# Issue order of the opening FFN: the Scalar and Vector streams for the first two weight units, the first-token transposes and the two input norms

A Trainium2 kernel in Tile, reviewed for correctness before it was run.

## The reference

~~~python
import math
import jax, jax.numpy as jnp
from jax import lax
import numpy as np
D_MODEL = 1024
BATCH = 1
SEQ = 256
DEPTH = 2
N_MEM = 256
POOL_WIDTH = 256
POOL_GROUPS = 4
POOL_GROUP_DIM = POOL_WIDTH // POOL_GROUPS
POOL_WINDOWS = (2, 4, 8, 16)
DA_HEADS = 4
DA_HEAD_DIM = 64
DA_V_DIM = 2 * DA_HEAD_DIM
DA_WIDTH = DA_HEADS * DA_V_DIM
CA_HEADS = 4
CA_HEAD_DIM = 64
CA_WIDTH = CA_HEADS * CA_HEAD_DIM
IN_SPLITS = (POOL_WIDTH, POOL_WIDTH + DA_WIDTH, POOL_WIDTH + 2 * DA_WIDTH, POOL_WIDTH + 3 * DA_WIDTH)
IN_WIDTH = POOL_WIDTH + 3 * DA_WIDTH + CA_WIDTH
N_BRANCH = 3
D_FF = 2816
ROPE_THETA = 500000.0
ROPE_DIM = DA_HEAD_DIM // 4
Q_BLOCK = 128
NORM_EPS = 1e-6
LAMBDA_STD = 0.1
kernel_name = "hybrid_pool_diffattn_memxattn_macaron_encoder"
def rms_norm(x, g):
    xf = x.astype(jnp.float32)
    xf = xf * lax.rsqrt(jnp.mean(xf * xf, axis=-1, keepdims=True) + NORM_EPS)
    return (xf * g.astype(jnp.float32)).astype(x.dtype)
def swiglu(h, w_up, w_down):
    a, b = jnp.split(h @ w_up, 2, axis=-1)
    return (jax.nn.silu(a) * b) @ w_down
def rope_tables(positions):
    inv = ROPE_THETA ** (-jnp.arange(0, ROPE_DIM, 2, dtype=jnp.float32) / ROPE_DIM)
    ang = positions.astype(jnp.float32)[..., None] * inv
    return jnp.cos(ang), jnp.sin(ang)
def apply_partial_rope(x, cos, sin):
    half = ROPE_DIM // 2
    x1, x2, xp = x[..., :half], x[..., half:ROPE_DIM], x[..., ROPE_DIM:]
    c = cos[:, :, None, None, :].astype(x.dtype)
    s = sin[:, :, None, None, :].astype(x.dtype)
    return jnp.concatenate([x1 * c - x2 * s, x2 * c + x1 * s, xp], axis=-1)
def multiscale_pool(u, w_group, scale):
    B, S, _ = u.shape
    uf = u.astype(jnp.float32)
    csum = jnp.concatenate([jnp.zeros_like(uf[:, :1]), jnp.cumsum(uf, axis=1)], axis=1)
    pos = jnp.arange(S)
    outs = []
    for gi, w in enumerate(POOL_WINDOWS):
        lo = jnp.clip(pos - w // 2, 0, S)
        hi = jnp.clip(pos + w // 2, 0, S)
        sl = slice(gi * POOL_GROUP_DIM, (gi + 1) * POOL_GROUP_DIM)
        cg = csum[:, :, sl]
        cnt = (hi - lo).astype(jnp.float32)[None, :, None]
        outs.append((cg[:, hi] - cg[:, lo]) / cnt - uf[:, :, sl])
    pooled = jnp.stack(outs, axis=2).astype(u.dtype)
    mixed = jnp.einsum('bsgc,gcd->bsgd', pooled, w_group)
    return mixed.reshape(B, S, POOL_WIDTH) * scale
def diff_attention(q, k, v, lam):
    B, S = q.shape[:2]
    nblk = S // Q_BLOCK
    qb = q.reshape(B, nblk, Q_BLOCK, DA_HEADS, 2, DA_HEAD_DIM).transpose(1, 0, 2, 3, 4, 5)
    scale = DA_HEAD_DIM ** -0.5
    def block(qi):
        s = jnp.einsum('bqhcd,bkhcd->bhcqk', qi, k, preferred_element_type=jnp.float32) * scale
        p = jax.nn.softmax(s, axis=-1)
        a = p[:, :, 0] - lam * p[:, :, 1]
        return jnp.einsum('bhqk,bkhe->bqhe', a.astype(v.dtype), v)
    o = lax.map(block, qb)
    return o.transpose(1, 0, 2, 3, 4).reshape(B, S, DA_HEADS, DA_V_DIM)
def memory_cross_attention(q, kv):
    B, M, _ = kv.shape
    k, v = jnp.split(kv, 2, axis=-1)
    k = k.reshape(B, M, CA_HEADS, CA_HEAD_DIM)
    v = v.reshape(B, M, CA_HEADS, CA_HEAD_DIM)
    s = jnp.einsum('bshd,bmhd->bhsm', q, k, preferred_element_type=jnp.float32) * (CA_HEAD_DIM ** -0.5)
    p = jax.nn.softmax(s, axis=-1).astype(v.dtype)
    return jnp.einsum('bhsm,bmhd->bshd', p, v)
def setup_inputs(seed: int = 0) -> dict:
    key = jax.random.key(seed)
    ks = jax.random.split(key, 32)
    f32 = jnp.float32
    def nrm(k, shape, fan_in):
        return jax.random.normal(k, shape, f32) * (fan_in ** -0.5)
    def gain(k, shape):
        return 1.0 + 0.05 * jax.random.normal(k, shape, f32)
    L, D = DEPTH, D_MODEL
    return {
        "x": jax.random.normal(ks[0], (BATCH, SEQ, D), f32),
        "mem": jax.random.normal(ks[1], (BATCH, N_MEM, D), f32),
        "positions": jnp.broadcast_to(jnp.arange(SEQ, dtype=jnp.int32), (BATCH, SEQ)),
        "ffn1_pre_g": gain(ks[2], (L, D)),
        "ffn1_w_up": nrm(ks[3], (L, D, 2 * D_FF), D),
        "ffn1_w_down": nrm(ks[4], (L, D_FF, D), D_FF),
        "ffn1_post_g": gain(ks[5], (L, D)),
        "mix_pre_g": gain(ks[6], (L, D)),
        "w_in": nrm(ks[7], (L, D, IN_WIDTH), D),
        "pool_w": nrm(ks[8], (L, POOL_GROUPS, POOL_GROUP_DIM, POOL_GROUP_DIM), POOL_GROUP_DIM),
        "pool_scale": gain(ks[9], (L, POOL_WIDTH)),
        "da_lambda_q1": LAMBDA_STD * jax.random.normal(ks[10], (L, DA_HEAD_DIM), f32),
        "da_lambda_k1": LAMBDA_STD * jax.random.normal(ks[11], (L, DA_HEAD_DIM), f32),
        "da_lambda_q2": LAMBDA_STD * jax.random.normal(ks[12], (L, DA_HEAD_DIM), f32),
        "da_lambda_k2": LAMBDA_STD * jax.random.normal(ks[13], (L, DA_HEAD_DIM), f32),
        "da_subln_g": gain(ks[14], (L, DA_V_DIM)),
        "mem_norm_g": gain(ks[15], (L, D)),
        "w_mem_kv": nrm(ks[16], (L, D, 2 * CA_WIDTH), D),
        "w_gate": nrm(ks[17], (L, D, N_BRANCH * D), D),
        "b_gate": 0.01 * jax.random.normal(ks[18], (L, N_BRANCH * D), f32),
        "w_br_pool": nrm(ks[19], (L, POOL_WIDTH, D), POOL_WIDTH),
        "w_br_da": nrm(ks[20], (L, DA_WIDTH, D), DA_WIDTH),
        "w_br_ca": nrm(ks[21], (L, CA_WIDTH, D), CA_WIDTH),
        "w_out": nrm(ks[22], (L, D, D), D),
        "mix_post_g": gain(ks[23], (L, D)),
        "ffn2_pre_g": gain(ks[24], (L, D)),
        "ffn2_w_up": nrm(ks[25], (L, D, 2 * D_FF), D),
        "ffn2_w_down": nrm(ks[26], (L, D_FF, D), D_FF),
        "ffn2_post_g": gain(ks[27], (L, D)),
    }
def reference(x, mem, positions, ffn1_pre_g, ffn1_w_up, ffn1_w_down, ffn1_post_g,
              mix_pre_g, w_in, pool_w, pool_scale, da_lambda_q1, da_lambda_k1,
              da_lambda_q2, da_lambda_k2, da_subln_g, mem_norm_g, w_mem_kv,
              w_gate, b_gate, w_br_pool, w_br_da, w_br_ca, w_out, mix_post_g,
              ffn2_pre_g, ffn2_w_up, ffn2_w_down, ffn2_post_g):
    B, S, _ = x.shape
    cos, sin = rope_tables(positions)
    f32 = jnp.float32
    for l in range(DEPTH):
        lam_init = 0.8 - 0.6 * math.exp(-0.3 * l)
        h = rms_norm(x, ffn1_pre_g[l])
        x = x + 0.5 * rms_norm(swiglu(h, ffn1_w_up[l], ffn1_w_down[l]), ffn1_post_g[l])
        h = rms_norm(x, mix_pre_g[l])
        u_pool, q_da, k_da, v_da, q_ca = jnp.split(h @ w_in[l], IN_SPLITS, axis=-1)
        y_pool = multiscale_pool(u_pool, pool_w[l], pool_scale[l])
        q = apply_partial_rope(q_da.reshape(B, S, DA_HEADS, 2, DA_HEAD_DIM), cos, sin)
        k = apply_partial_rope(k_da.reshape(B, S, DA_HEADS, 2, DA_HEAD_DIM), cos, sin)
        v = v_da.reshape(B, S, DA_HEADS, DA_V_DIM)
        lam = (jnp.exp(jnp.sum(da_lambda_q1[l].astype(f32) * da_lambda_k1[l].astype(f32)))
               - jnp.exp(jnp.sum(da_lambda_q2[l].astype(f32) * da_lambda_k2[l].astype(f32)))
               + lam_init)
        o = diff_attention(q, k, v, lam)
        y_da = (rms_norm(o, da_subln_g[l]) * (1.0 - lam_init)).reshape(B, S, DA_WIDTH)
        kv = rms_norm(mem, mem_norm_g[l]) @ w_mem_kv[l]
        y_ca = memory_cross_attention(q_ca.reshape(B, S, CA_HEADS, CA_HEAD_DIM), kv).reshape(B, S, CA_WIDTH)
        g_pool, g_da, g_ca = jnp.split(jax.nn.sigmoid(h @ w_gate[l] + b_gate[l]), N_BRANCH, axis=-1)
        merged = (g_pool * (y_pool @ w_br_pool[l])
                  + g_da * (y_da @ w_br_da[l])
                  + g_ca * (y_ca @ w_br_ca[l]))
        x = x + rms_norm(merged @ w_out[l], mix_post_g[l])
        h = rms_norm(x, ffn2_pre_g[l])
        x = x + 0.5 * rms_norm(swiglu(h, ffn2_w_up[l], ffn2_w_down[l]), ffn2_post_g[l])
    return x
_drawn_inputs = setup_inputs
def setup_inputs(seed=0):
    import zlib
    import numpy as np
    out = dict(_drawn_inputs(seed))
    spreads = {}
    factors = {}
    for name, (base, spread) in spreads.items():
        noise = np.random.default_rng([zlib.crc32(name.encode()), seed]).standard_normal(out[name].shape)
        drawn = base * np.exp(spread * noise) if base else spread * noise
        out[name] = __import__('jax').numpy.asarray(drawn.astype(out[name].dtype))
    for name, factor in factors.items():
        out[name] = (out[name] * factor).astype(out[name].dtype)
    return out
~~~

## The kernel before

This version passed the check below.

~~~python
import math
from contextlib import ExitStack
import concourse.bass as bass
import concourse.tile as tile
from concourse import mybir
from concourse.masks import make_identity
from concourse._compat import with_exitstack
F32 = mybir.dt.float32
F32R = mybir.dt.float32r
BF16 = mybir.dt.bfloat16
I32 = mybir.dt.int32
AF = mybir.ActivationFunctionType
ALU = mybir.AluOpType
AX = mybir.AxisListType
P = 128
D = 1024
KT = D // P
S = 256
DEPTH = 2
D_FF = 2816
NUP = D_FF // P
NPR = NUP // 2
EPS = 1e-6
MAGIC = 12582912.0
TURN = 6.283185
HEADS = 4
QSCALE = 64 ** -0.5
WARM = (6, 3, 6)
T_FIRST = 14
FINE = 5
T_DOWN = 26
T_UP = 36
T_ROPE = 13
T_DA = (275, 298, 341, 356)
T_PV = (282, 306, 349, 371)
T_LN = (321, 392)
T_CA = (412, 438)
T_CAV = (432, 442)
N_CST = 2 * S + 16 + 80
@with_exitstack
def encoder_kernel(ctx, tc, x_d, mem_d, pos_d, w_d, gains_d, cols_d, lamv_d, poolw_d, cst_d, out_d):
    nc = tc.nc
    PSUM = bass.MemoryType.PSUM
    const = ctx.enter_context(tc.tile_pool(name="const", bufs=1))
    rawp = ctx.enter_context(tc.tile_pool(name="rawp", bufs=3))
    wts = ctx.enter_context(tc.tile_pool(name="wts", bufs=5))
    xts = ctx.enter_context(tc.tile_pool(name="xts", bufs=2))
    hids = ctx.enter_context(tc.tile_pool(name="hids", bufs=12))
    mixp = ctx.enter_context(tc.tile_pool(name="mixp", bufs=1))
    s4 = ctx.enter_context(tc.tile_pool(name="s4", bufs=2))
    s2 = ctx.enter_context(tc.tile_pool(name="s2", bufs=5))
    gbp = ctx.enter_context(tc.tile_pool(name="gbp", bufs=2))
    small = ctx.enter_context(tc.tile_pool(name="small", bufs=8))
    accp = ctx.enter_context(tc.tile_pool(name="accp", bufs=4, space=PSUM))
    mmp = ctx.enter_context(tc.tile_pool(name="mmp", bufs=2, space=PSUM))
    def acc_bank():
        return accp.tile([P, 512], F32, name="acc")
    def ma_bank():
        return mmp.tile([P, 512], F32, name="ma")
    def mb_bank():
        return mmp.tile([P, 512], F32, name="mb")
    def t2(shape=(P, 512), dt=F32):
        return s2.tile(list(shape), dt, name="s2")
    def sm(n):
        return small.tile([P, n], F32, name="sm")
    x = [const.tile([P, D], F32, name=f"x{c}") for c in range(2)]
    def load_x(c):
        for b in range(2):
            fs = slice(b * 512, (b + 1) * 512)
            nc.sync.dma_start(out=x[c][:, fs], in_=x_d[c * P:(c + 1) * P, fs])
    def gain(row):
        g = gbp.tile([P, D], F32, name="gain")
        nc.sync.dma_start(out=g, in_=gains_d[row].partition_broadcast(P))
        return g
    nxt = [0, 0]
    first_low, first_high = [], []
    first_x = {}
    raws = []
    fine = [0]
    def load_unit(parts=1):
        raw = rawp.tile([P, 2048], F32, name="raw")
        n = 2048 // parts
        for i in range(parts):
            nc.sync.dma_start(out=raw[:, i * n:(i + 1) * n], in_=w_d[nxt[0]][:, i * n:(i + 1) * n])
        nxt[0] += 1
        raws.append(raw)
    def next_unit():
        parts = 4 if fine[0] > 0 else 2
        fine[0] -= 1
        if not raws:
            load_unit()
        raw = raws.pop(0)
        h = wts.tile([P, 2048], F32R, name="wh")
        l = wts.tile([P, 2048], F32R, name="wl")
        n = 2048 // parts
        for s in range(parts):
            cs = slice(s * n, (s + 1) * n)
            high = nc.scalar.copy(out=h[:, cs], in_=raw[:, cs])
            low = nc.vector.tensor_tensor(out=l[:, cs], in0=raw[:, cs], in1=h.bitcast(F32)[:, cs], op=ALU.subtract)
            if nxt[1] == 0:
                first_low.append(low)
                first_high.append(high)
        nxt[1] += 1
        return h, l
    mhalf = const.tile([P, 4], F32, name="mhalf")
    nc.gpsimd.memset(mhalf, -0.5)
    ident = const.tile([P, P], F32, name="ident")
    make_identity(nc, ident)
    def issue_after(late, early):
        for i in late:
            tc.add_manual_dep(i.ins, early.ins.name, mybir.DependencyInfo(mybir.DependencyClass.NoSync, mybir.DependencyReason.DATA),
                              reason="issue order")
    def in_order(ins):
        for early, late in zip(ins, ins[1:]):
            issue_after([late], early)
    def rsqrt(v, n, r=None):
        r = sm(n) if r is None else r
        nc.gpsimd.tensor_tensor(out=r, in0=v, in1=mhalf[:, :n], op=ALU.pow)
        return r
    def rstd_of(halves, fold=1.0, between=None, into=None, behind=None):
        s = sm(2)
        for i, h in enumerate(halves):
            junk = small.tile([P, 512], BF16, name="junk", bufs=2)
            sq = nc.scalar.activation(out=junk, in_=h, func=AF.Square, scale=fold / 32.0, accum_out=s[:, i:i + 1])
            if behind:
                issue_after([sq], behind)
        v = sm(1)
        var = nc.vector.tensor_scalar(out=v, in0=s[:, 0:1], scalar1=s[:, 1:2], scalar2=fold * fold * EPS, op0=ALU.add, op1=ALU.add)
        if between:
            between(var)
        return rsqrt(v, 1, into)
    def split(ps, h, l):
        high = nc.scalar.copy(out=h, in_=ps)
        return high, nc.vector.tensor_tensor(out=l, in0=ps, in1=h.bitcast(F32), op=ALU.subtract)
    def halves(t):
        return [t[:, 0:512], t[:, 512:1024]]
    def xt_pair():
        t = xts.tile([P, 2, 2, KT, P], F32R, name="xhl")
        return t[:, 0], t[:, 1], t.rearrange("p s c k t -> p (s c) k t")
    def first_tokens(c, xx, behind):
        tps = []
        for b in range(2):
            ps = mb_bank()
            for k in range(4):
                i = 4 * b + k
                tps.append(nc.tensor.transpose(out=ps[:, k * P:(k + 1) * P], in_=x[c][:, i * P:(i + 1) * P], identity=ident))
            ks = slice(4 * b, 4 * b + 4)
            g = colt[:, 3 * DEPTH + 4 * b:3 * DEPTH + 4 * b + 4].unsqueeze(2).broadcast_to([P, 4, P])
            xg = t2((P, 4, P))
            gained = nc.vector.tensor_tensor(out=xg, in0=ps.rearrange("p (k t) -> p k t", t=P), in1=g, op=ALU.mult)
            first_x[c, b] = (gained, *split(xg, xx[0][:, c, ks, :], xx[1][:, c, ks, :]))
            if behind:
                issue_after(tps[-4:], behind.pop(0))
        return tps
    def pre_norm(c, src, g, xx):
        xh, xl, _ = xx
        xn = s4.tile([P, D], F32, name="s4")
        def gained(var):
            for b in range(2):
                fs = slice(b * 512, (b + 1) * 512)
                issue_after([nc.vector.tensor_tensor(out=xn[:, fs], in0=src[b], in1=g[:, fs], op=ALU.mult)], var)
        r = rstd_of(src, 1.0, gained)
        for b in range(2):
            fs = slice(b * 512, (b + 1) * 512)
            nc.vector.tensor_scalar(out=xn[:, fs], in0=xn[:, fs], scalar1=r, scalar2=None, op0=ALU.mult)
        def turn():
            tps = []
            for b in range(2):
                ps = mb_bank()
                for k in range(4):
                    i = 4 * b + k
                    tps.append(nc.tensor.transpose(out=ps[:, k * P:(k + 1) * P], in_=xn[:, i * P:(i + 1) * P], identity=ident))
                pv = ps.rearrange("p (k t) -> p k t", t=P)
                split(pv, xh[:, c, b * 4:b * 4 + 4, :], xl[:, c, b * 4:b * 4 + 4, :])
            return tps
        return turn
    def post_norm(c, banks, g, half_step):
        ts = [t2(), t2()]
        def gained(var):
            for b in range(2):
                nc.vector.tensor_tensor(out=ts[b], in0=banks[b], in1=g[:, b * 512:(b + 1) * 512], op=ALU.mult)
        r = rstd_of(banks, 2.0 if half_step else 1.0, gained)
        for b in range(2):
            fs = slice(b * 512, (b + 1) * 512)
            nc.vector.scalar_tensor_tensor(out=x[c][:, fs], in0=ts[b], scalar=r, in1=x[c][:, fs], op0=ALU.mult, op1=ALU.add)
    def mm3(out, pairs):
        n = 3 * len(pairs)
        done = []
        i = 0
        for (ah, al), (bh, bl) in pairs:
            for lhsT, rhs in ((ah, bh), (ah, bl), (al, bh)):
                done.append(nc.tensor.matmul(out=out, lhsT=lhsT, rhs=rhs, start=(i == 0), stop=(i == n - 1)))
                i += 1
        return done
    def kview(w):
        return w[0].rearrange("p (k m) -> p k m", k=KT), w[1].rearrange("p (k m) -> p k m", k=KT)
    def form_a(out, w, ms, xx):
        wh, wl = kview(w)
        return mm3(out, [((wh[:, k, ms], wl[:, k, ms]), (xx[0][:, :, k, :], xx[1][:, :, k, :])) for k in range(KT)])
    def form_a2(out, w, ms, xx):
        wh, wl = kview(w)
        full, low = out, out[:, 0:S]
        for k in range(KT):
            todo = [(full, wh, xx[2][:, :, k, :]), (low, wl, xx[2][:, 0:2, k, :])]
            if k == KT - 1:
                todo.reverse()
            for o, ww, rhs in todo:
                nc.tensor.matmul(out=o, lhsT=ww[:, k, ms], rhs=rhs, start=(k == 0 and o is full), stop=(k == KT - 1 and o is full))
    def form_b(out, w, c, xx):
        wh, wl = kview(w)
        return mm3(out, [((xx[0][:, c, k, :], xx[1][:, c, k, :]), (wh[:, k, :], wl[:, k, :])) for k in range(KT)])
    def form_b2(out, lo, hi, c, xx):
        pairs = []
        for i, w in enumerate((lo, hi)):
            wh, wl = (t.rearrange("p (k m) -> p k m", k=4) for t in w)
            pairs += [((xx[0][:, c, 4 * i + k, :], xx[1][:, c, 4 * i + k, :]), (wh[:, k, :], wl[:, k, :])) for k in range(4)]
        return mm3(out, pairs)
    def rows_chunk(c, banks, todo, lhs_of, first, last):
        done = []
        for b in range(2):
            fs = slice(b * 512, (b + 1) * 512)
            for (w, kk) in todo:
                wh = w[0].rearrange("p (k m) -> p k m", k=2)
                wl = w[1].rearrange("p (k m) -> p k m", k=2)
                for k in range(2):
                    ah, al = lhs_of(c, kk, k)
                    for i, (a, ww) in enumerate(((ah, wh), (ah, wl), (al, wh))):
                        done.append(nc.tensor.matmul(
                            out=banks[b], lhsT=a, rhs=ww[:, k, fs],
                            start=(kk == first and k == 0 and i == 0),
                            stop=(kk == last and k == 1 and i == 2),
                        ))
        return done
    def tail(banks, todo, lhs_of, first, last, g_post, half_step, finish, between):
        for c in range(2):
            if banks[c] is None:
                banks[c] = [acc_bank(), acc_bank()]
            done = rows_chunk(c, banks[c], todo, lhs_of, first, last)
            if c == 0:
                between()
            if c == 1 and tps:
                issue_after(tps, done[T_DOWN])
            post_norm(c, banks[c], g_post, half_step)
            tps = finish(c)
        return tps
    def ffn(i, xx, late, g_post, finish, ahead, raw_rstd=None):
        fine[0] = FINE
        hid = {}
        acc = [[None, None], [None, None]]
        def hid_pair(p):
            hid[p] = (hids.tile([P, 2, 2, P], F32R, name="hid"), hids.tile([P, 2, 2, P], F32R, name="hid"))
            return hid[p]
        def lhs_of(c, kk, k):
            return hid[kk][0][:, c, k, :], hid[kk][1][:, c, k, :]
        def down(p):
            w = next_unit()
            if p == 0:
                for c in range(2):
                    acc[c] = [acc_bank(), acc_bank()]
            for c in range(2):
                rows_chunk(c, acc[c], [(w, p)], lhs_of, 0, NPR - 1)
        pending = []
        def flush():
            while pending:
                pending.pop(0)()
        def up(p, c, ws):
            ps = ma_bank()
            now = form_b2(ps, ws[0], ws[1], c, xx)
            flush()
            sg = t2((P, 2, P))
            gate, value = (ps[:, 256 * j:256 * j + 256].rearrange("p (u m) -> p u m", u=2) for j in range(2))
            hn = t2((P, 2, P))
            if raw_rstd:
                nc.scalar.activation(out=sg, in_=gate, func=AF.Silu, scale=raw_rstd[c])
                nc.vector.scalar_tensor_tensor(out=hn, in0=value, scalar=raw_rstd[c], in1=sg, op0=ALU.mult, op1=ALU.mult)
            else:
                nc.scalar.activation(out=sg, in_=gate, func=AF.Silu)
                nc.vector.tensor_tensor(out=hn, in0=value, in1=sg, op=ALU.mult)
            def turn():
                tp = mb_bank()
                for u in range(2):
                    nc.tensor.transpose(out=tp[:, u * P:(u + 1) * P], in_=hn[:, u, :], identity=ident)
                tv = tp[:, 0:256].rearrange("p (u t) -> p u t", u=2)
                split(tv, hid[p][0][:, c], hid[p][1][:, c])
            pending.append(turn)
            return now
        def up2(p, u):
            w = next_unit()
            banks = [ma_bank(), mb_bank()]
            for i in range(2):
                form_a2(banks[i], w, slice(i * P, (i + 1) * P), xx)
            flush()
            t = t2()
            for i in range(2):
                half = t[:, i * S:(i + 1) * S]
                nc.scalar.copy(out=half, in_=banks[i][:, S:2 * S])
                nc.vector.tensor_tensor(out=half, in0=banks[i][:, 0:S], in1=half, op=ALU.add)
            nc.scalar.activation(out=t[:, 0:S], in_=t[:, 0:S], func=AF.Silu)
            nc.vector.tensor_tensor(out=t[:, 0:S], in0=t[:, 0:S], in1=t[:, S:2 * S], op=ALU.mult)
            split(t[:, 0:S].rearrange("p (c t) -> p c t", c=2), hid[p][0][:, :, u, :], hid[p][1][:, :, u, :])
        ws = [(next_unit(), next_unit()) for _ in range(1 if raw_rstd else 2)]
        if raw_rstd:
            (ga, ha, la), (gb, hb, lb) = first_x[0, 0], first_x[0, 1]
            (gc, hc, lc), (gd, hd, ld) = first_x[1, 0], first_x[1, 1]
            in_order([ha, first_high[0], hb, *first_high[1:4]])
            in_order([ga, gb, la, first_low[0], lb, *first_low[1:4], gc, gd, lc, ld])
            for c, behind in ((0, first_high[3]), (1, hd)):
                rstd_of(halves(x[c]), 1.0, None, raw_rstd[c], behind)
            ws.append((next_unit(), next_unit()))
        for p in range(2):
            hid_pair(p)
        done = []
        order = [(0, 0), (0, 1), (1, 0), (1, 1)] if i > 0 else [(0, 0), (1, 0), (0, 1), (1, 1)]
        for c, p in order:
            now = up(p, c, ws[p])
            done += now
            if len(done) == (48 if i > 0 else 24):
                issue_after(late, done[T_UP if i > 0 else T_FIRST])
        for p in range(2, NPR):
            hid_pair(p)
            if raw_rstd:
                w2 = (next_unit(), next_unit())
                for c in range(2):
                    up(p, c, w2)
            else:
                for u in range(2):
                    up2(p, u)
            if p - 2 <= NPR - 4:
                down(p - 2)
            if p == 4:
                turns = ahead()
            if p == 6:
                for t in turns:
                    t()
        todo = [(next_unit(), p) for p in range(NPR - 3, NPR)]
        return tail(acc, todo, lhs_of, 0, NPR - 1, g_post, True, finish, flush)
    cst = const.tile([P, N_CST], F32, name="cst")
    colt = const.tile([P, DEPTH * 3 + KT], F32, name="colt")
    rst = const.tile([P, 2], F32, name="rst")
    lamt = const.tile([P, DEPTH * 2], F32, name="lamt")
    lams = const.tile([P, DEPTH * 2], F32, name="lams")
    lamc = const.tile([P, DEPTH], F32, name="lamc")
    gsub = const.tile([P, DEPTH], F32, name="gsub")
    csd = const.tile([P, 2, 16], F32, name="csd")
    snd = const.tile([P, 2, 16], F32, name="snd")
    lam_init = [0.8 - 0.6 * math.exp(-0.3 * l) for l in range(DEPTH)]
    def setup():
        nc.sync.dma_start(out=cst, in_=cst_d)
        lv = t2((P, DEPTH, 2, 2, 64))
        nc.sync.dma_start(out=lv.rearrange("p l i j d -> p (l i j d)"), in_=lamv_d.partition_broadcast(P))
        pos_i = const.tile([P, 2], I32, name="pos_i")
        nc.sync.dma_start(out=pos_i, in_=pos_d)
        prod = t2((P, DEPTH, 2, 64))
        nc.vector.tensor_tensor(out=prod, in0=lv[:, :, :, 0, :], in1=lv[:, :, :, 1, :], op=ALU.mult)
        nc.vector.reduce_sum(out=lams, in_=prod.rearrange("p l i d -> p (l i) d"), axis=AX.X)
        pf = sm(2)
        nc.vector.tensor_copy(out=pf, in_=pos_i)
        inv = cst[:, 2 * S:2 * S + 16].rearrange("p (c f) -> p c f", c=2)
        rc = cst[:, 2 * S + 16:2 * S + 96].rearrange("p (j n) -> p j n", j=5)
        ang = t2((P, 2, 8))
        nc.vector.tensor_tensor(out=ang, in0=inv, in1=pf.unsqueeze(2).broadcast_to([P, 2, 8]), op=ALU.mult)
        angf = ang.rearrange("p c f -> p (c f)")
        pieces = t2((P, 3, 16))
        pb = const.tile([P, 2, 16], BF16, name="pb")
        for i in range(2):
            nc.vector.tensor_copy(out=pb[:, i, :], in_=angf)
            nc.vector.tensor_copy(out=pieces[:, i, :], in_=pb[:, i, :])
            nc.vector.tensor_tensor(out=angf, in0=angf, in1=pieces[:, i, :], op=ALU.subtract)
        nc.vector.tensor_copy(out=pieces[:, 2, :], in_=angf)
        pr = t2((P, 3, 5, 16))
        for i in range(3):
            nc.vector.tensor_tensor(out=pr[:, i], in0=rc, in1=pieces[:, i, :].unsqueeze(1).broadcast_to([P, 5, 16]), op=ALU.mult)
        prf = pr.rearrange("p i j n -> p (i j n)")
        tmp = t2((P, 240))
        def fract(t, tm):
            nc.vector.tensor_scalar(out=tm, in0=t, scalar1=MAGIC, scalar2=None, op0=ALU.add)
            nc.vector.tensor_scalar(out=tm, in0=tm, scalar1=-MAGIC, scalar2=None, op0=ALU.add)
            nc.vector.tensor_tensor(out=t, in0=t, in1=tm, op=ALU.subtract)
        fract(prf, tmp)
        turns = const.tile([P, 32], F32, name="turns")
        nc.vector.reduce_sum(out=turns[:, 0:16], in_=pr.rearrange("p i j n -> p n (i j)"), axis=AX.X)
        fract(turns[:, 0:16], tmp[:, 0:16])
        nc.vector.tensor_scalar(out=turns[:, 16:32], in0=turns[:, 0:16], scalar1=0.25, scalar2=None, op0=ALU.add)
        fract(turns[:, 16:32], tmp[:, 16:32])
        tv = turns.rearrange("p (z c f) -> p z c f", z=2, c=2)
        nc.scalar.activation(out=snd[:, :, 8:16], in_=tv[:, 0], func=AF.Sin, scale=TURN)
        nc.scalar.activation(out=snd[:, :, 0:8], in_=tv[:, 0], func=AF.Sin, scale=-TURN)
        nc.scalar.activation(out=csd[:, :, 0:8], in_=tv[:, 1], func=AF.Sin, scale=TURN)
        nc.vector.tensor_copy(out=csd[:, :, 8:16], in_=csd[:, :, 0:8])
    def preload(func, after):
        t = sm(1)
        i = nc.scalar.activation(out=t, in_=mhalf[:, 0:1], func=func)
        if after is not None:
            issue_after([i], after)
        return i
    def softmax_exp(banks, z):
        mx = sm(4)
        for m, b in enumerate(banks):
            nc.vector.reduce_max(out=mx[:, 2 * m:2 * m + 2], in_=b.rearrange("p (h k) -> p h k", h=2), axis=AX.X)
        nm = sm(4)
        nc.vector.tensor_scalar(out=nm, in0=mx, scalar1=-QSCALE, scalar2=None, op0=ALU.mult)
        es = []
        for m, b in enumerate(banks):
            e = t2((P, 2, S))
            for hh in range(2):
                i = 2 * m + hh
                last_exp[0] = nc.scalar.activation(out=e[:, hh, :], in_=b[:, hh * S:(hh + 1) * S], func=AF.Exp,
                                                   scale=QSCALE, bias=nm[:, i:i + 1], accum_out=z[:, i:i + 1])
            es.append(e)
        return es
    last_exp = [None]
    def lambdas():
        nc.scalar.activation(out=lamt, in_=lams, func=AF.Exp)
        for l in range(DEPTH):
            nc.vector.tensor_scalar(out=lamc[:, l:l + 1], in0=lamt[:, 2 * l:2 * l + 1], scalar1=lamt[:, 2 * l + 1:2 * l + 2],
                                    scalar2=lam_init[l], op0=ALU.subtract, op1=ALU.add)
            g = nc.vector.tensor_scalar(out=gsub[:, l:l + 1], in0=colt[:, l * 3 + 2:l * 3 + 3], scalar1=1.0 - lam_init[l], scalar2=None, op0=ALU.mult)
            issue_after([g], first_low[3])
        nc.vector.tensor_scalar(out=lamc, in0=lamc, scalar1=-1.0, scalar2=None, op0=ALU.mult)
    def transposed(a, ins):
        tp = mb_bank()
        for hh in range(2):
            for kt in range(2):
                i = hh * 2 + kt
                ins.append(nc.tensor.transpose(out=tp[:, i * P:(i + 1) * P], in_=a[:, hh, kt * P:(kt + 1) * P], identity=ident))
        at = t2((P, 2, 2, P))
        nc.scalar.copy(out=at.rearrange("p h k q -> p (h k q)"), in_=tp)
        return at
    def mem_norm(l):
        g = gain(l * 10 + 3)
        mm = xt_pair()
        turns = []
        for c in range(2):
            m = []
            for b in range(2):
                t = hids.tile([P, 512], F32, name="hid")
                nc.sync.dma_start(out=t, in_=mem_d[c * P:(c + 1) * P, b * 512:(b + 1) * 512])
                m.append(t)
            turns.append(pre_norm(c, m, g, mm))
        return mm, turns
    def mix(l, xx, late, mm, finish):
        fine[0] = FINE
        if l == 0:
            lambdas()
        colb = l * 3
        qkT = wts.tile([P, 2, 2, HEADS, P], F32, name="wh")
        qT, kT = qkT[:, 0], qkT[:, 1]
        kv = wts.tile([P, 2048], F32, name="wl")
        v = kv[:, 0:1024].rearrange("p (c m) -> p c m", c=2)
        qc = kv[:, 1024:1536].rearrange("p (t s) -> p t s", t=2)
        kc = kv[:, 1536:2048].rearrange("p (t s) -> p t s", t=2)
        vc = mixp.tile([P, 2, S], F32, name="vc")
        up = mixp.tile([P, 2, S + 16], F32, name="up")
        pooled = mixp.tile([P, 2, S], F32, name="pooled")
        pw = mixp.tile([P, 2, P], F32, name="pw")
        nc.sync.dma_start(out=pw, in_=poolw_d[l])
        ws = [next_unit() for _ in range(4)]
        done, wait = [], []
        for c in range(2):
            qk = s4.tile([P, D], F32, name="s4")
            for p in range(2):
                ps = ma_bank()
                now = form_b2(ps, ws[2 * p], ws[2 * p + 1], c, xx)
                done += now
                if c == 0 and p == 1:
                    issue_after(late, done[T_UP])
                issue_after(wait, now[T_ROPE])
                wait = []
                nc.scalar.copy(out=qk[:, p * 512:(p + 1) * 512], in_=ps)
            g = qk.rearrange("p (g d) -> p g d", d=64)
            a = t2((P, 16, 16))
            b = t2((P, 16, 16))
            nc.vector.tensor_tensor(out=a, in0=g[:, :, 0:16], in1=csd[:, c, :].unsqueeze(1).broadcast_to([P, 16, 16]), op=ALU.mult)
            nc.vector.tensor_tensor(out=b[:, :, 0:8], in0=g[:, :, 8:16], in1=snd[:, c, 0:8].unsqueeze(1).broadcast_to([P, 16, 8]), op=ALU.mult)
            nc.vector.tensor_tensor(out=b[:, :, 8:16], in0=g[:, :, 0:8], in1=snd[:, c, 8:16].unsqueeze(1).broadcast_to([P, 16, 8]), op=ALU.mult)
            nc.vector.tensor_tensor(out=g[:, :, 0:16], in0=a, in1=b, op=ALU.add)
            for dst, off in ((qT, 0), (kT, 512)):
                tp = mb_bank()
                for h in range(HEADS):
                    wait.append(nc.tensor.transpose(out=tp[:, h * P:(h + 1) * P], in_=qk[:, off + h * P:off + (h + 1) * P], identity=ident))
                nc.scalar.copy(out=dst[:, c], in_=tp.rearrange("p (h t) -> p h t", h=HEADS))
        ws = [next_unit() for _ in range(2)]
        fill, placed = [], []
        def place(at):
            placed.append((at, []))
            return placed[-1][1]
        for c in range(2):
            ps = ma_bank()
            now = form_b2(ps, ws[0], ws[1], c, xx)
            fill += now
            issue_after(wait, now[T_ROPE])
            wait = []
            nc.scalar.copy(out=v[:, c, :], in_=ps)
        w = next_unit()
        ps = ma_bank()
        for t in range(2):
            fill += form_a(ps[:, t * S:(t + 1) * S], w, slice(t * P, (t + 1) * P), xx)
        nc.vector.memset(up[:, :, 0:8], 0.0)
        nc.vector.memset(up[:, :, S + 8:S + 16], 0.0)
        nc.scalar.copy(out=up[:, :, 8:S + 8], in_=ps.rearrange("p (t s) -> p t s", t=2))
        w = next_unit()
        ps = ma_bank()
        for t in range(2):
            fill += form_a(ps[:, t * S:(t + 1) * S], w, slice(t * P, (t + 1) * P), xx)
        nc.scalar.copy(out=qc.rearrange("p t s -> p (t s)"), in_=ps)
        w = next_unit()
        ps = ma_bank()
        for t in range(2):
            fill += form_a(ps[:, t * S:(t + 1) * S], w, slice(t * P, (t + 1) * P), mm)
        nc.scalar.copy(out=kc.rearrange("p t s -> p (t s)"), in_=ps)
        w = next_unit()
        ps = ma_bank()
        for c in range(2):
            fill += form_b(ps[:, c * 256:(c + 1) * 256], w, c, mm)
        nc.scalar.copy(out=vc.rearrange("p c m -> p (c m)"), in_=ps)
        yh, yl, _ = xt_pair()
        for c in range(2):
            cs = slice(c * P, (c + 1) * P)
            ob = acc_bank()
            for hp in range(2):
                banks = [acc_bank(), acc_bank()]
                for hh in range(2):
                    for m in range(2):
                        rs = slice(64 * m, 64 * m + 64)
                        nc.tensor.matmul(out=banks[m][:, hh * S:(hh + 1) * S], lhsT=qT[rs, c, 2 * hp + hh, :], rhs=kT[rs, :, 2 * hp + hh, :],
                                         start=True, stop=True)
                z = sm(4)
                e0, e1 = softmax_exp(banks, z)
                r = sm(4)
                nc.vector.reciprocal(out=r, in_=z)
                nr = sm(2)
                nc.vector.tensor_scalar(out=nr, in0=r[:, 2:4], scalar1=lamc[:, l:l + 1], scalar2=None, op0=ALU.mult)
                for hh in range(2):
                    nc.vector.tensor_scalar(out=e0[:, hh, :], in0=e0[:, hh, :], scalar1=r[:, hh:hh + 1], scalar2=None, op0=ALU.mult)
                    nc.vector.scalar_tensor_tensor(out=e0[:, hh, :], in0=e1[:, hh, :], scalar=nr[:, hh:hh + 1], in1=e0[:, hh, :],
                                                   op0=ALU.mult, op1=ALU.add)
                at = transposed(e0, place(T_DA[2 * c + hp]))
                pv = place(T_PV[2 * c + hp])
                for hh in range(2):
                    h = 2 * hp + hh
                    for kt in range(2):
                        pv.append(nc.tensor.matmul(out=ob[:, h * P:(h + 1) * P], lhsT=at[:, hh, kt, :], rhs=v[:, kt, h * P:(h + 1) * P],
                                                   start=(kt == 0), stop=(kt == 1)))
            ss = sm(4)
            for h in range(HEADS):
                junk = small.tile([P, 512], BF16, name="junk", bufs=2)
                nc.scalar.activation(out=junk[:, 0:P], in_=ob[:, h * P:(h + 1) * P], func=AF.Square, scale=P ** -0.5, accum_out=ss[:, h:h + 1])
            vv = sm(4)
            nc.vector.tensor_scalar(out=vv, in0=ss, scalar1=EPS, scalar2=None, op0=ALU.add)
            r = rsqrt(vv, 4)
            on = t2((P, HEADS, P))
            nc.vector.tensor_tensor(out=on, in0=ob.rearrange("p (h e) -> p h e", h=HEADS), in1=r.unsqueeze(2).broadcast_to([P, HEADS, P]), op=ALU.mult)
            tp = mb_bank()
            ln = place(T_LN[c])
            for h in range(HEADS):
                ln.append(nc.tensor.transpose(out=tp[:, h * P:(h + 1) * P], in_=on[:, h, :], identity=ident))
            tv = tp.rearrange("p (h q) -> p h q", h=HEADS)
            nc.scalar.activation(out=yh[:, c, 2:6, :], in_=tv, func=AF.Copy, scale=gsub[:, l:l + 1])
            nc.vector.scalar_tensor_tensor(out=yl[:, c, 2:6, :], in0=tv, scalar=gsub[:, l:l + 1], in1=yh.bitcast(F32)[:, c, 2:6, :],
                                           op0=ALU.mult, op1=ALU.subtract)
        for c in range(2):
            cs = slice(c * P, (c + 1) * P)
            banks = [acc_bank(), acc_bank()]
            for t in range(2):
                for m in range(2):
                    rs = slice(64 * m, 64 * m + 64)
                    nc.tensor.matmul(out=banks[m][:, t * S:(t + 1) * S], lhsT=qc[rs, t, cs], rhs=kc[rs, t, :], start=True, stop=True)
            z = sm(4)
            es = softmax_exp(banks, z)
            r = sm(4)
            nc.vector.reciprocal(out=r, in_=z)
            yb = acc_bank()
            for m in range(2):
                for t in range(2):
                    i = 2 * m + t
                    nc.vector.tensor_scalar(out=es[m][:, t, :], in0=es[m][:, t, :], scalar1=r[:, i:i + 1], scalar2=None, op0=ALU.mult)
                pt = transposed(es[m], place(T_CA[c]))
                pv = place(T_CAV[c])
                for t in range(2):
                    hs = slice((2 * t + m) * 64, (2 * t + m) * 64 + 64)
                    for kt in range(2):
                        pv.append(nc.tensor.matmul(out=yb[64 * m:64 * m + 64, t * P:(t + 1) * P], lhsT=vc[:, kt, hs], rhs=pt[:, t, kt, :],
                                                   start=(kt == 0), stop=(kt == 1)))
            split(yb[:, 0:256].rearrange("p (t q) -> p t q", t=2), yh[:, c, 6:8, :], yl[:, c, 6:8, :])
        rcnt = cst[:, 0:2 * S].rearrange("p (t s) -> p t s", t=2)
        W = S + 16
        pa = s4.tile([P, 2, W], F32, name="s4")
        pb = s4.tile([P, 2, W], F32, name="s4")
        nc.vector.tensor_tensor(out=pa[:, :, 1:W], in0=up[:, :, 0:W - 1], in1=up[:, :, 1:W], op=ALU.add)
        lo, hi = slice(0, 64), slice(64, 128)
        cen = slice(8, 8 + S)
        nc.vector.tensor_tensor(out=pooled[lo, 0, :], in0=pa[lo, 0, cen], in1=rcnt[lo, 0, :], op=ALU.mult)
        nc.vector.tensor_tensor(out=pb[:, :, 2:W - 1], in0=pa[:, :, 1:W - 2], in1=pa[:, :, 3:W], op=ALU.add)
        nc.vector.tensor_tensor(out=pooled[hi, 0, :], in0=pb[hi, 0, cen], in1=rcnt[hi, 0, :], op=ALU.mult)
        nc.vector.tensor_tensor(out=pa[:, 1, 4:W - 3], in0=pb[:, 1, 2:W - 5], in1=pb[:, 1, 6:W - 1], op=ALU.add)
        nc.vector.tensor_tensor(out=pooled[lo, 1, :], in0=pa[lo, 1, cen], in1=rcnt[lo, 1, :], op=ALU.mult)
        nc.vector.tensor_tensor(out=pb[hi, 1, 8:W - 7], in0=pa[hi, 1, 4:W - 11], in1=pa[hi, 1, 12:W - 3], op=ALU.add)
        nc.vector.tensor_tensor(out=pooled[hi, 1, :], in0=pb[hi, 1, cen], in1=rcnt[hi, 1, :], op=ALU.mult)
        nc.vector.tensor_tensor(out=pooled, in0=pooled, in1=up[:, :, cen], op=ALU.subtract)
        ps = mb_bank()
        for t in range(2):
            nc.tensor.matmul(out=ps[:, t * S:(t + 1) * S], lhsT=pw[:, t, :], rhs=pooled[:, t, :], start=True, stop=True)
        for t in range(2):
            sc = colt[:, colb + t:colb + t + 1]
            pv = ps[:, t * S:(t + 1) * S].rearrange("p (c s) -> p c s", c=2)
            nc.scalar.activation(out=yh[:, :, t, :], in_=pv, func=AF.Copy, scale=sc)
            nc.vector.scalar_tensor_tensor(out=yl[:, :, t, :], in0=pv, scalar=sc, in1=yh.bitcast(F32)[:, :, t, :],
                                           op0=ALU.mult, op1=ALU.subtract)
        gates = {}
        for br in range(3):
            bias = gain(l * 10 + 7 + br)
            for b in range(2):
                lo, hi = next_unit(), next_unit()
                for c in range(2):
                    ps = ma_bank()
                    fill += form_b2(ps, lo, hi, c, xx)
                    gt = hids.tile([P, 512], F32, name="hid")
                    nc.vector.tensor_tensor(out=gt, in0=ps, in1=bias[:, b * 512:(b + 1) * 512], op=ALU.add)
                    gates[br, b, c] = gt
        for at, ins in placed:
            issue_after(ins, fill[at])
        for b in range(2):
            for c in range(2):
                for br in range(3):
                    gt = gates[br, b, c]
                    sg = nc.scalar.activation(out=gt, in_=gt, func=AF.Sigmoid)
                    issue_after([sg], last_exp[0])
        preload(AF.Silu, sg)
        mg = xt_pair()
        turns = []
        ws = [(next_unit(), next_unit()) for _ in range(2)]
        spans = [(0, 2), (2, 6), (6, 8)]
        def merged(b, c):
            banks = [ma_bank(), mb_bank(), acc_bank()]
            wv = [tuple(t.rearrange("p (k m) -> p k m", k=4) for t in w) for w in ws[b]]
            for i, (k0, k1) in enumerate(spans):
                mm3(banks[i], [((yh[:, c, k, :], yl[:, c, k, :]), (wv[k // 4][0][:, k % 4, :], wv[k // 4][1][:, k % 4, :]))
                               for k in range(k0, k1)])
            if len(turns) > 1:
                turns.pop(0)()
            ts = [gates[br, b, c] for br in range(3)]
            for br in range(3):
                nc.vector.tensor_tensor(out=ts[br], in0=banks[br], in1=ts[br], op=ALU.mult)
                if br == 1:
                    nc.vector.tensor_tensor(out=ts[0], in0=ts[0], in1=ts[1], op=ALU.add)
            nc.vector.tensor_tensor(out=ts[0], in0=ts[0], in1=ts[2], op=ALU.add)
            def turn():
                tp = mb_bank()
                for k in range(4):
                    nc.tensor.transpose(out=tp[:, k * P:(k + 1) * P], in_=ts[0][:, k * P:(k + 1) * P], identity=ident)
                tv = tp.rearrange("p (k t) -> p k t", k=4)
                split(tv, mg[0][:, c, 4 * b:4 * b + 4, :], mg[1][:, c, 4 * b:4 * b + 4, :])
            turns.append(turn)
        for c in range(2):
            for b in range(2):
                merged(b, c)
        turns.pop(0)()
        def lhs_of(c, kk, k):
            return mg[0][:, c, 2 * kk + k, :], mg[1][:, c, 2 * kk + k, :]
        g_post = gain(l * 10 + 4)
        todo = [(next_unit(), i) for i in range(4)]
        return tail([None, None], todo, lhs_of, 0, 3, g_post, False, finish, turns.pop(0))
    stages = []
    for l in range(DEPTH):
        stages += [("ffn", l, 0), ("mix", l, 2), ("ffn", l, 5)]
    preload(AF.Silu, None)
    cur = xt_pair()
    load_x(0)
    nc.sync.dma_start(out=colt, in_=cols_d)
    load_unit(4)
    load_x(1)
    load_unit(2)
    load_unit()
    warm = s2.tile([P, 512], BF16, name="s2")
    nc.vector.memset(warm, 0.0)
    wb = acc_bank()
    warms = [[nc.tensor.matmul(out=wb, lhsT=warm[:, 0:P], rhs=warm, start=True, stop=True) for _ in range(n)] for n in WARM]
    tps = first_tokens(0, cur, [w[-1] for w in warms[:2]])
    issue_after(warms[1], tps[3])
    issue_after(warms[2], tps[7])
    late = first_tokens(1, cur, None)
    for i, (kind, l, row) in enumerate(stages):
        nx = {}
        def finish(c):
            if i + 1 == len(stages):
                for b in range(2):
                    fs = slice(b * 512, (b + 1) * 512)
                    nc.sync.dma_start(out=out_d[c * P:(c + 1) * P, fs], in_=x[c][:, fs])
                return []
            if c == 0:
                nx["xx"] = xt_pair()
                nx["g"] = gain(stages[i + 1][1] * 10 + stages[i + 1][2])
            return pre_norm(c, halves(x[c]), nx["g"], nx["xx"])()
        if kind == "ffn":
            def ahead():
                if i == 0:
                    setup()
                if row == 0:
                    nx["mem"], turns = mem_norm(l)
                    return turns
                return []
            late = ffn(i, cur, late, gain(l * 10 + row + 1), finish, ahead, [rst[:, c:c + 1] for c in range(2)] if i == 0 else None)
        else:
            late = mix(l, cur, late, mem, finish)
        cur, mem = nx.get("xx"), nx.get("mem")
def _constants(np):
    c = np.zeros((P, N_CST), np.float32)
    pos = np.arange(S)
    for gi, w in enumerate((2, 4, 8, 16)):
        cnt = np.clip(pos + w // 2, 0, S) - np.clip(pos - w // 2, 0, S)
        rows = slice(64 * (gi % 2), 64 * (gi % 2) + 64)
        cols = slice((gi // 2) * S, (gi // 2 + 1) * S)
        c[rows, cols] = (1.0 / cnt).astype(np.float32)
    inv = 500000.0 ** (-np.arange(0, 16, 2) / 16.0)
    c[:, 2 * S:2 * S + 16] = np.tile(inv.astype(np.float32), 2)
    num = 0x28BE60DB9391054A7F09D5F47D4D377
    bits = 124
    rest = num
    for j in range(5):
        top = rest.bit_length()
        sh = max(top - 12, 0)
        piece = rest >> sh
        c[:, 2 * S + 16 + 16 * j:2 * S + 32 + 16 * j] = np.float32(math.ldexp(piece, sh - bits))
        rest -= piece << sh
    return c
def _pack(a, np):
    L = DEPTH
    units = []
    def cols(w, idx):
        units.append(np.ascontiguousarray(w[:, idx].reshape(KT, P, 256).transpose(1, 0, 2)).reshape(P, 2048))
    def wide(w, idx):
        both = w[:, idx].reshape(2, 4, P, 512).transpose(0, 2, 1, 3)
        units.extend(np.ascontiguousarray(both[i]).reshape(P, 2048) for i in range(2))
    def rows(w, j):
        units.append(np.ascontiguousarray(w[256 * j:256 * (j + 1)].reshape(2, P, D).transpose(1, 0, 2)).reshape(P, 2048))
    def ffn(up, down, first):
        for p in range(NPR):
            if p < 2 or first:
                wide(up, np.r_[256 * p:256 * p + 256, D_FF + 256 * p:D_FF + 256 * p + 256])
            else:
                for i in (2 * p, 2 * p + 1):
                    cols(up, np.r_[P * i:P * i + P, D_FF + P * i:D_FF + P * i + P])
            if 0 <= p - 2 <= NPR - 4:
                rows(down, p - 2)
        for p in range(NPR - 3, NPR):
            rows(down, p)
    for l in range(L):
        ffn(a["ffn1_w_up"][l], a["ffn1_w_down"][l], l == 0)
        wi = a["w_in"][l]
        for s in (256, 768, 1280):
            wide(wi, slice(s, s + 512))
        for s in (0, 1792):
            cols(wi, slice(s, s + 256))
        for s in (0, 256):
            cols(a["w_mem_kv"][l], slice(s, s + 256))
        for i in range(6):
            wide(a["w_gate"][l], slice(512 * i, 512 * i + 512))
        br = np.concatenate([a["w_br_pool"][l], a["w_br_da"][l], a["w_br_ca"][l]], axis=0)
        for i in range(2):
            wide(br, slice(512 * i, 512 * i + 512))
        for j in range(4):
            rows(a["w_out"][l], j)
        ffn(a["ffn2_w_up"][l], a["ffn2_w_down"][l], False)
    return np.stack(units)
def kernel(**inputs):
    import numpy as np
    import concourse.bacc as bacc
    from concourse.bass_utils import run_bass_kernel_spmd
    a = {k: np.asarray(v) for k, v in inputs.items()}
    L = DEPTH
    norms = ("ffn1_pre_g", "ffn1_post_g", "mix_pre_g", "mem_norm_g", "mix_post_g", "ffn2_pre_g", "ffn2_post_g")
    gains = np.concatenate([np.concatenate([np.stack([a[n][l] for n in norms]), a["b_gate"][l].reshape(3, D)]) for l in range(L)])
    cols = []
    for l in range(L):
        cols += [a["pool_scale"][l].reshape(2, P), a["da_subln_g"][l].reshape(1, P)]
    cols.append(a["ffn1_pre_g"][0].reshape(KT, P))
    cols = np.ascontiguousarray(np.concatenate(cols, axis=0).T)
    lamv = np.concatenate([a[n][l] for l in range(L) for n in ("da_lambda_q1", "da_lambda_k1", "da_lambda_q2", "da_lambda_k2")])
    poolw = np.zeros((L, P, 2, P), np.float32)
    for g in range(4):
        r = slice(64 * (g % 2), 64 * (g % 2) + 64)
        poolw[:, r, g // 2, r] = a["pool_w"][:, g]
    arrays = {
        "x": np.ascontiguousarray(a["x"][0]),
        "mem": np.ascontiguousarray(a["mem"][0]),
        "pos": np.ascontiguousarray(a["positions"].reshape(2, P).T),
        "w": _pack(a, np),
        "gains": gains,
        "cols": cols,
        "lamv": lamv,
        "poolw": poolw,
        "cst": _constants(np),
    }
    nc = bacc.Bacc("TRN2", target_bir_lowering=False, num_devices=1)
    args = [nc.dram_tensor(f"in_{n}", v.shape, mybir.dt.from_np(v.dtype), kind="ExternalInput").ap() for n, v in arrays.items()]
    out = nc.dram_tensor("out", (S, D), F32, kind="ExternalOutput").ap()
    with tile.TileContext(nc) as tc:
        encoder_kernel(tc, *args, out)
    r = run_bass_kernel_spmd(nc, [{f"in_{n}": v for n, v in arrays.items()}], core_ids=[0])
    return np.asarray(r.results[0]["out"]).reshape(1, S, D)
~~~

## The change

The start of the first FFN is latency-bound, so the change fixes the complete order in which ScalarE and VectorE issue their opening work. It records the high and low splits of the first two weight units instead of one, and interleaves them with the gain and split of both token chunks. `rstd_of` gains a mode that returns its variance and square instructions, so that the two raw-input norms take fixed places in the same chains. The arithmetic is unchanged; only the issue order moves.

~~~diff
--- before.py
+++ after.py
@@ -96,9 +96,9 @@
         for s in range(parts):
             cs = slice(s * n, (s + 1) * n)
             high = nc.scalar.copy(out=h[:, cs], in_=raw[:, cs])
             low = nc.vector.tensor_tensor(out=l[:, cs], in0=raw[:, cs], in1=h.bitcast(F32)[:, cs], op=ALU.subtract)
-            if nxt[1] == 0:
+            if nxt[1] < 2:
                 first_low.append(low)
                 first_high.append(high)
         nxt[1] += 1
         return h, l
@@ -116,20 +116,19 @@
     def rsqrt(v, n, r=None):
         r = sm(n) if r is None else r
         nc.gpsimd.tensor_tensor(out=r, in0=v, in1=mhalf[:, :n], op=ALU.pow)
         return r
-    def rstd_of(halves, fold=1.0, between=None, into=None, behind=None):
-        s = sm(2)
+    def rstd_of(halves, fold=1.0, between=None, into=None, listed=False):
+        s, sq = sm(2), []
         for i, h in enumerate(halves):
             junk = small.tile([P, 512], BF16, name="junk", bufs=2)
-            sq = nc.scalar.activation(out=junk, in_=h, func=AF.Square, scale=fold / 32.0, accum_out=s[:, i:i + 1])
-            if behind:
-                issue_after([sq], behind)
+            sq.append(nc.scalar.activation(out=junk, in_=h, func=AF.Square, scale=fold / 32.0, accum_out=s[:, i:i + 1]))
         v = sm(1)
         var = nc.vector.tensor_scalar(out=v, in0=s[:, 0:1], scalar1=s[:, 1:2], scalar2=fold * fold * EPS, op0=ALU.add, op1=ALU.add)
         if between:
             between(var)
-        return rsqrt(v, 1, into)
+        r = rsqrt(v, 1, into)
+        return (var, sq) if listed else r
     def split(ps, h, l):
         high = nc.scalar.copy(out=h, in_=ps)
         return high, nc.vector.tensor_tensor(out=l, in0=ps, in1=h.bitcast(F32), op=ALU.subtract)
     def halves(t):
@@ -301,12 +300,13 @@
         ws = [(next_unit(), next_unit()) for _ in range(1 if raw_rstd else 2)]
         if raw_rstd:
             (ga, ha, la), (gb, hb, lb) = first_x[0, 0], first_x[0, 1]
             (gc, hc, lc), (gd, hd, ld) = first_x[1, 0], first_x[1, 1]
-            in_order([ha, first_high[0], hb, *first_high[1:4]])
-            in_order([ga, gb, la, first_low[0], lb, *first_low[1:4], gc, gd, lc, ld])
-            for c, behind in ((0, first_high[3]), (1, hd)):
-                rstd_of(halves(x[c]), 1.0, None, raw_rstd[c], behind)
+            sq = [rstd_of(halves(x[c]), 1.0, None, raw_rstd[c], True) for c in range(2)]
+            (va, sa), (vb, sb) = sq
+            hs, ls = first_high, first_low
+            in_order([ha, hs[0], hb, *hs[1:4], *sa, *hs[4:8], hc, hd, *sb])
+            in_order([ga, gb, la, ls[0], lb, *ls[1:4], gc, *ls[4:6], gd, *ls[6:8], va, lc, ld, vb])
             ws.append((next_unit(), next_unit()))
         for p in range(2):
             hid_pair(p)
         done = []
~~~

## The check

The check is the build for the chip, then a run in the instruction-level simulator with its race detector on. The run must end, and the outputs must be finite and agree with the reference within bounds. The ways it can end:

A. it passes
B. a data race: two accesses to the same memory (SBUF, PSUM or DRAM) that nothing orders, a PSUM bank conflict among them
C. a semaphore race: a wait that different increments can meet, or an increment or clear that is not ordered with a wait and can change what the wait sees
D. deadlock or hang: instructions wait on each other for ever, whether the build finds the cycle, the simulator stops, or the run times out
E. NaN or inf turns up in an output or on the way
F. wrong values: finite, but they differ from the reference by more than the check allows
G. a read of memory that was never written or still holds another tile's data, or an access out of bounds
H. the build refuses the kernel: no space, an operand or instruction that the hardware rules do not allow, or a check of the builder such as low-precision accumulation
I. the chip stops the program with an error

## The review, before the run

The arithmetic does not change. The risk is in the ordering edges: two long chains are added to a graph that already holds manual edges running against trace order.

**Units and indices.** `fine[0] = FINE` is 5, so the first two `next_unit()` calls each split in four parts. With `nxt[1] < 2`, `first_low` and `first_high` hold eight entries when the chains are built. `ls[0:4]` belongs to unit 0 and `ls[4:8]` to unit 1. `lambdas()` still uses `first_low[3]`, the same instruction as before. Safe.

**`rstd_of`.** Callers without `listed` still receive `r`. The listed call returns `(var, sq)`, and the result tile is `raw_rstd[c]`, which was passed in. `junk` has 2 slots, reused in order by `sa` then `sb`. The `sm` tag sees five tiles against 8 slots. Safe.

**Other slots.** `warm` and four `xg` tiles fill the five `s2` slots. The four `mb` banks rotate over two slots, freed by `ga` and `gb`. Both fit.

**Scalar chain.** The order is `ha, hs0, hb, hs1..3, sa, hs4..7, hc, hd, sb`. `hc` and `hd` need `gc` and `gd`. The high splits of unit 1 come before `hc`, so this chain alone makes nothing wait on later work.

**Vector chain.** The order is `ga, gb, la, ls0, lb, ls1..3, gc, ls4, ls5, gd, ls6, ls7, va, lc, ld, vb`. `gc` now stands before `ls[4]`. In the old chain `gc` came after `ls[3]`, and the low splits of unit 1 were free to issue earlier.

What does `gc` wait for?
- `gc` is the gain multiply of `first_tokens(1, ...)` with `b == 0`. It reads the `mb` bank filled by that chunk's first four transposes.
- Those transposes are in `late`. For `i == 0`, `issue_after(late, done[T_UP if i > 0 else T_FIRST])` runs at `len(done) == 24`, which is after `up(0, 0, ws[0])`. `T_FIRST` is 14 and the diff leaves it alone.

What is `done[14]`?
- `form_b2` lists four pairs from unit 0, then four from unit 1.
- `mm3` issues `(ah, bh), (ah, bl), (al, bh)` for each pair, so unit 0 takes indices 0 to 11.
- Index 12 reads unit 1's `wh[:, 0, :]`, written by `hs[4]`.
- Index 13 reads unit 1's `wl[:, 0, :]`, columns 0 to 511, written by `ls[4]`.
- Index 14 is the third product of that pair. It accumulates into the same `ma` bank, and Tile keeps same-bank writes in order, so it follows index 13.

The edges close into a ring:
- `done[13]` needs `ls[4]` (data).
- `done[14]` follows `done[13]` (same PSUM bank).
- The chunk 1 transposes follow `done[14]` (`T_FIRST` edge).
- `gc` needs those transposes (data).
- `ls[4]` follows `gc` (the new `in_order`).

No slot count or timing opens this ring. VectorE is a strict FIFO queue (the Trainium skill, "TensorE: Matmul & The Clock Gate"), so even emitted code with that order would stall. More likely the scheduler runs out of ready instructions while the kernel is being built.

The old version had no such ring, because `ls[4]` was not chained behind `gc`. With `T_FIRST` at 12 or lower, the transposes would wait only on `hs[4]` or on unit 0, and this ring would vanish.

**Could it be escaped?** Only if the scheduler ignored NoSync edges or let accumulating matmuls of one bank pass each other. The first would make every `issue_after` in the file pointless. The second would let a matmul run ahead of the one carrying `start=True`.

**Races, uninitialised reads, numerics.** Every data access is as before, and NoSync edges only add order. No new read, shape or dtype appears.

Least trust: `gc, *ls[4:6]` in the Vector `in_order`, taken together with `T_FIRST = 14`.

A 6%, B 1%, C 0.5%, D 90%, E 0.3%, F 0.7%, G 0.5%, H 0.9%, I 0.1%.

Forecast: D

## The result

The version deadlocked.

~~~text
DeadlockException: Deadlock detected!
Tile up_6605 (needed by I-6928, InstMemset from kernel.py::498) is waiting for a slot of tag 'up' (without tag= or offset=, a tile's tag is its name) of pool 'mixp' (bufs=1); all of that tag's slots are held by up_1722.
Tile raw_378 (needed by I-379, InstDMACopy from kernel.py::84) is waiting for a slot of tag 'raw' (without tag= or offset=, a tile's tag is its name) of pool 'rawp' (bufs=3); all of that tag's slots are held by raw_122, raw_125, raw_229.
Tile gain_1604 (needed by I-1605, InstDMACopy from kernel.py::73) is waiting for a slot of tag 'gain' (without tag= or offset=, a tile's tag is its name) of pool 'gbp' (bufs=2); all of that tag's slots are held by gain_181, gain_780.
Tile pw_6607 (needed by I-6608, InstDMACopy from kernel.py::456) is waiting for a slot of tag 'pw' (without tag= or offset=, a tile's tag is its name) of pool 'mixp' (bufs=1); all of that tag's slots are held by pw_1724.
If the tiles on a line above must be live at the same time, raise bufs= for their tag or give some of them another tag.
  line 797, in kernel: with tile.TileContext(nc) as tc:
~~~

## Why

**The fault.** The new Vector chain puts `gc` in front of the low splits of weight unit 1: `*ls[1:4], gc, *ls[4:6], gd, *ls[6:8]`. An edge that was already in the file makes `gc` depend on one of those splits. `issue_after(late, done[T_UP if i > 0 else T_FIRST])` holds the chunk 1 transposes behind `done[14]` of the first `up`.

In `form_b2`, unit 0 gives four pairs, which are products 0 to 11. Product 12 reads `wh` of unit 1 and product 13 reads `wl` of unit 1, columns 0 to 511. With four parts of 512 columns, `ls[4]` writes exactly those columns. Product 14 accumulates into the same bank after product 13.

The ring is therefore:
- `ls[4]` is issued after `gc`, by the new chain.
- `gc` reads the transposes of chunk 1.
- Those transposes come after `done[14]`.
- `done[14]` follows `done[13]` in the bank.
- `done[13]` reads what `ls[4]` writes.

The old chain had `gc` after `ls[3]` and left unit 1's low splits out, so the ring was open.

**How the message comes about.** The tool lists slots, not the ring. The printed numbers can be counted if tiles and instructions share one counter:
- `raw_122` plus two DMAs leads to `raw_125`. These are `load_unit(2)` and `load_unit()`, units 1 and 2.
- From `gain_181` come one DMA, ten numbers for each of units 0 and 1, sixteen for the two `rstd_of` calls and ten for unit 2. The next number is `raw_229`, unit 3.
- After it come one DMA, ten numbers for unit 3's splits, four `hid` tiles, 131 numbers for the four `up` calls and two more `hid` tiles. The next is `raw_378`, unit 4.

In code order the holders are units 1, 2 and 3, and the waiter is unit 4, the first unit of `p == 2`. Unit 0 is absent, so its slot has gone to unit 3. Unit 1 keeps its slot because `ls[4]` has not read it. The `wl` tiles of units 2 and 3 are first written after unit 1's, so their low splits are held back too, and their raw tiles stay.

`mix` runs twice. `up_1722` and `pw_1724` belong to the first call, and `up_6605` and `pw_6607` to the second. The later tiles wait for the earlier ones, whose readers lie behind the stuck matmuls. `gain_1604` likewise comes after its holders, one of which is `gain_181`, read only in the first FFN's tail.

These waits are consequences. The ring contains no slot, so raising `bufs=` as the message suggests would not open it (not run).

**Repair.** None is shown. Either of these is enough to open the ring, and neither was run:
- Set `T_FIRST = 12`. The transposes then follow product 12, which needs `hs[4]` but no low split of unit 1.
- Move `gc` behind `ls[4]`: `*ls[1:5], gc, ls[5], gd`. Product 13 needs no other low split of unit 1.

Both remove the cycle itself. The `listed` mode of `rstd_of`, the test `nxt[1] < 2` and the new Scalar chain do not form the ring. The test only collects the instructions that are chained later.

**Not settled.** The message names neither `gc` nor `ls[4]`. No run shows that a repaired version builds, or that it is faster.

## On a chip

The build stopped, so nothing reached a chip. If both streams were emitted in the order these edges demand, the chip would hang: VectorE would wait at `gc` in front of `ls[4]`, while TensorE waited at product 13 in front of the transposes. This rests on the code and on the Trainium skill's page "TensorE: Matmul & The Clock Gate", which gives VectorE a strict FIFO queue and keeps matmuls in program order.

## The review in hindsight

The forecast was right and named the ring. The deciding step was turning the constant 14 into operands: "Index 13 reads unit 1's `wl[:, 0, :]`, columns 0 to 511, written by `ls[4]`." Without it the Vector chain looks harmless, because `gc` and `ls[4]` share no data. The second necessary step was following `late` from `first_tokens` into `ffn`, to an edge that the diff does not touch.

The review also expected the scheduler to run out of ready instructions during the build, and that is where it stopped.

One gap did not affect the verdict. The slot check covered `s2`, `mb`, `sm` and `junk`, but not `raw` and `wl`. Counting those would have predicted the `raw` line of the message: with `wl` of unit 1 unwritten, units 1, 2 and 3 fill the three `raw` slots and unit 4 finds none. The review's list of safe slots therefore gives no warning that the tool would report slots rather than the cycle.

## What to carry to other kernels

When an issue-order chain is extended, list every manual edge that already touches its members or the instructions they depend on (here the `late` edge, which touches the transposes and not `gc`), and walk the union of data edges and order edges for a ring. Turn an index such as `done[14]` into the operands of that instruction and of those before it in the same bank, because a position in a matmul list is a dependency on particular weight slices. A slot message at build time can be only the trace of a ring elsewhere: find the earliest holder in code order and ask which of its readers cannot issue before adding buffers.
